# A change to a kernel

A Trainium2 kernel in raw Bass. Each change is traced through the code before it is run; then its result is given, and at the end why.

## The inputs

From the reference program:

~~~python
D_MODEL = 2048
BATCH = 1
SEQ = 256
DEPTH = 2
DEC_BATCH = 8
DEC_SEQ = 8
PAST_LEN = 2048
PAGE_SIZE = 128
M_HEADS = 8
M_DQK = D_MODEL // (2 * M_HEADS)
M_DV = D_MODEL // M_HEADS
M_CHUNK = 64
GATE_CAP = 15.0
H_DK = 128
H_HEADS = D_MODEL // H_DK
H_DV = D_MODEL // H_HEADS
H_FDIM = H_HEADS * H_DK
H_CHUNK = 32
FF_DIM = -(-8 * D_MODEL // (3 * 256)) * 256
N_MLSTM = (DEPTH + 1) // 2
N_HGRN = DEPTH // 2
M_IN = 2 * M_HEADS * M_DQK + 2 * M_HEADS * M_DV + 2 * M_HEADS
H_IN = 2 * H_FDIM + 2 * H_HEADS * H_DV
EPS = 1e-6
kernel_name = 'hybrid_mlstm_hgrn2_step'
_drawn_inputs = setup_inputs
def setup_inputs(seed: int = 0) -> dict:
    key = jax.random.key(seed)
    ks = jax.random.split(key, 24)
    nrm = jax.random.normal
    f32 = jnp.float32
    return {
        'x_prompt': nrm(ks[0], (BATCH, SEQ, D_MODEL), f32),
        'x_sample': nrm(ks[1], (DEC_BATCH, DEC_SEQ, D_MODEL), f32),
        'state_mlstm_C': 0.5 * nrm(ks[2], (N_MLSTM, DEC_BATCH, M_HEADS, M_DQK, M_DV), f32),
        'state_mlstm_n': jnp.abs(nrm(ks[3], (N_MLSTM, DEC_BATCH, M_HEADS, M_DQK), f32)),
        'state_mlstm_m': nrm(ks[4], (N_MLSTM, DEC_BATCH, M_HEADS), f32),
        'state_hgrn_S': 0.5 * nrm(ks[5], (N_HGRN, DEC_BATCH, H_HEADS, H_DK, H_DV), f32),
        'norm_mix_g': 1.0 + 0.02 * nrm(ks[6], (DEPTH, D_MODEL), f32),
        'norm_ffn_g': 1.0 + 0.02 * nrm(ks[7], (DEPTH, D_MODEL), f32),
        'norm_final_g': 1.0 + 0.02 * nrm(ks[8], (D_MODEL,), f32),
        'mlstm_w_in': nrm(ks[9], (N_MLSTM, D_MODEL, M_IN), f32) * D_MODEL ** -0.5,
        'mlstm_b_gates': jnp.concatenate([0.1 * nrm(ks[10], (N_MLSTM, M_HEADS), f32),
                                          3.0 + 3.0 * jax.random.uniform(ks[11], (N_MLSTM, M_HEADS), f32)], axis=-1),
        'mlstm_head_norm_g': 1.0 + 0.02 * nrm(ks[12], (N_MLSTM, M_HEADS * M_DV), f32),
        'mlstm_w_out': nrm(ks[13], (N_MLSTM, M_HEADS * M_DV, D_MODEL), f32) * (M_HEADS * M_DV) ** -0.5,
        'hgrn_w_in': nrm(ks[14], (N_HGRN, D_MODEL, H_IN), f32) * D_MODEL ** -0.5,
        'hgrn_lower_bounds': 0.1 * nrm(ks[15], (DEPTH, H_FDIM), f32),
        'hgrn_g_norm_g': 1.0 + 0.02 * nrm(ks[16], (N_HGRN, H_HEADS * H_DV), f32),
        'hgrn_w_out': nrm(ks[17], (N_HGRN, H_HEADS * H_DV, D_MODEL), f32) * (H_HEADS * H_DV) ** -0.5,
        'ffn_w_up': nrm(ks[18], (DEPTH, D_MODEL, 2 * FF_DIM), f32) * D_MODEL ** -0.5,
        'ffn_w_down': nrm(ks[19], (DEPTH, FF_DIM, D_MODEL), f32) * FF_DIM ** -0.5,
    }
def setup_inputs(seed=0):
    import zlib
    import numpy as np
    out = dict(_drawn_inputs(seed))
    spreads = {}
    factors = {'norm_final_g': 8.181,
     'mlstm_head_norm_g': 3.888,
     'hgrn_g_norm_g': 21.439,
     'norm_ffn_g': 2.93}
    for name, (base, spread) in spreads.items():
        noise = np.random.default_rng([zlib.crc32(name.encode()), seed]).standard_normal(out[name].shape)
        drawn = base * np.exp(spread * noise) if base else spread * noise
        out[name] = __import__('jax').numpy.asarray(drawn.astype(out[name].dtype))
    for name, factor in factors.items():
        out[name] = (out[name] * factor).astype(out[name].dtype)
    return out
~~~

## The kernel

This version passes the check below. Parts that the changes do not touch are left out, as marked.

~~~python
from contextlib import ExitStack
import concourse.bass as bass
from concourse import mybir
P = 128
D = 2048
KT = D // P
TP = 256
NB, TB = 8, 8
TS = NB * TB
T = TP + TS
ROW_GROUPS = 4
TW = T + TS
MH, MDV = 8, 256
# ... lines 14 to 20 left out
QK_SCALE = float(P) ** -0.5
# ... lines 22 to 29 left out
    def __init__(self, name, base, iters, per, k, ring, raw_before, weights, rows, columns, banks=2):
        self.name, self.base, self.iters, self.per, self.k = name, base, iters, per, k
        self.ring, self.raw_before, self.weights, self.rows, self.columns = ring, raw_before, weights, rows, columns
        self.banks = banks
        self.first_tile = 0
        self.end = base + iters * per
# ... lines 36 to 63 left out
def plan(w_m_in, w_m_out, w_h_in, w_h_out, w_up, w_down):
    phases, raw = [], [0, 0, 0, 0]
    def add(name, iters, per, k, weights, row0, columns, ring=4, banks=2):
        rows = weights.rearrange("(k p) m -> p k m", p=P)[:, row0:row0 + k, :]
# ... lines 68 to 79 left out
        for g, (first, n) in enumerate(GROUPS):
# ... lines 81 to 92 left out
def need(engine, semaphore, value):
    if not isinstance(value, int) or value > 0:
        engine.wait_ge(semaphore, value)
def trunk(nc, x_prompt, x_sample, C_in, n_in, m_in, S_in, norm_mix_g, norm_ffn_g, norm_final_g,
# ... lines 97 to 99 left out
    phases = plan(mlstm_w_in[0], mlstm_w_out[0], hgrn_w_in[0], hgrn_w_out[0],
                  [ffn_w_up[0], ffn_w_up[1]], [ffn_w_down[0], ffn_w_down[1]])
    by_name = {p.name: p for p in phases}
    with ExitStack() as ctx:
        ctx.enter_context(nc.allow_non_contiguous_dma(reason="64 stabilisers and 16 biases, one word each"))
        def sb(name, shape, dt=F32):
            return ctx.enter_context(nc.sbuf_tensor(name, shape, dt))
        def sem(name):
            return ctx.enter_context(nc.semaphore(name))
        x = sb("x", [P, KT, T])
        h_hi = sb("h_hi", [P, KT, T], F32R)
        h_lo = sb("h_lo", [P, KT, T], F32R)
        g_hi = sb("g_hi", [P, KT, T], F32R)
        g_lo = sb("g_lo", [P, KT, T], F32R)
# ... lines 114 to 116 left out
        ident = sb("ident", [P, P])
        ones = sb("ones", [P, P])
# ... lines 119 to 125 left out
        gains = sb("gains", [P, 7 * KT])
        bounds = sb("bounds", [P, 2, KT])
        rstd = sb("rstd", [P, T])
        rstd_cols = sb("rstd_cols", [P, 3])
        eps_col = sb("eps_col", [P, 1])
# ... lines 131 to 137 left out
        GAIN_MIX, GAIN_FFN, GAIN_FINAL, GAIN_M, GAIN_H = (0, KT), (2 * KT, 3 * KT), 4 * KT, 5 * KT, 6 * KT
# ... lines 139 to 176 left out
        x_tok = carve(3, D)
# ... lines 178 to 180 left out
        wg_raw = carve(KT, 2 * MH)
        sumsq = carve(T)
        square = carve(2, T)
# ... lines 184 to 187 left out
        row_pick, wg = carve(40), carve(KT, 2 * MH)
# ... lines 189 to 191 left out
        carve.at = 2 * TW + 2 * TW + 2 * T
# ... lines 193 to 240 left out
        y_tok = carve(3, D)
        y_T = carve(2, T)
        y_end = carve.at
        assert y_end <= ARENA - (TP + P + TS)
        bank = [ctx.enter_context(nc.psum_tensor(f"bank{i}", [P, 512], F32)) for i in range(8)]
        MX = bank[2:8]
        I_TURNED, K_TURNED, OLD = bank[2][:, 0:3 * P], bank[3][:, 0:3 * P], bank[7][:, 2 * P:3 * P]
        FAR_LEVEL, ACROSS = bank[4][:, 0:P], bank[5][:, 2 * P:3 * P]
# ... lines 249 to 254 stand in the diff
        NUMERATORS = (MX[2], MX[3], MX[5])
        M_TURNED = (MX[1], MX[4])
        NEW_C, NEW_S = (0, 2, 3, 5), (0, 1, 2, 3)
        raw_landed = [sem(f"raw_landed{i}") for i in range(4)]
        passed = sem("passed")
        hi_done, lo_done = sem("hi_done"), sem("lo_done")
        gemm_done, evac_done = sem("gemm_done"), sem("evac_done")
        X_PARTS = ((0, 2), (2, 6), (6, 11), (11, KT))
        x_landed = [sem(f"x_landed{i}") for i in range(len(X_PARTS))]
# ... lines 264 to 270 stand in the diff
        rows_hi, rows_ready = sem("rows_hi"), sem("rows_ready")
        gates_scaled, gates_capped, gates_summed, gates_exp = sem("gates_scaled"), sem("gates_capped"), sem("gates_summed"), sem("gates_exp")
        sq_cols_ready, sq_diag_ready = sem("sq_cols_ready"), sem("sq_diag_ready")
        rows_turned, rows_kept, m_stored = sem("rows_turned"), sem("rows_kept"), sem("m_stored")
        x_done, x_hi_done, x_sq_done, x_lo_done = sem("x_done"), sem("x_hi_done"), sem("x_sq_done"), sem("x_lo_done")
        sumsq_ready, sum_done, rstd_ready = sem("sumsq_ready"), sem("sum_done"), sem("rstd_ready")
        m_row, m_turned, m_kept, m_expo, m_weights = sem("m_row"), sem("m_turned"), sem("m_kept"), sem("m_expo"), sem("m_weights")
        m_den, m_ratio, m_oturned = sem("m_den"), sem("m_ratio"), sem("m_oturned")
        m_wk, m_vturned, m_vkept, m_qw = sem("m_wk"), sem("m_vturned"), sem("m_vkept"), sem("m_qw")
        m_scores, m_att, m_num, m_hs = sem("m_scores"), sem("m_att"), sem("m_num"), sem("m_hs")
        m_sq, m_sig, m_rstd, m_gated = sem("m_sq"), sem("m_sig"), sem("m_rstd"), sem("m_gated")
        m_new0, m_new1, m_vhalf = sem("m_new0"), sem("m_new1"), sem("m_vhalf")
        m_Cp, m_C0, m_C1 = sem("m_Cp"), sem("m_C0"), sem("m_C1")
        C_landed, C_stored = sem("C_landed"), sem("C_stored")
        n_turned, n_done, n_stored = sem("n_turned"), sem("n_done"), sem("n_stored")
        g_gsig, g_scaled = sem("g_gsig"), sem("g_scaled")
        g_fsig, g_f, g_logf = sem("g_fsig"), sem("g_f"), sem("g_logf")
        g_sums, g_exps = sem("g_sums"), sem("g_exps")
        g_diff, g_pairexp = [sem(f"g_diff{i}") for i in range(3)], [sem(f"g_pairexp{i}") for i in range(3)]
        g_pair, g_keys, g_turned, g_levels = sem("g_pair"), sem("g_keys"), sem("g_turned"), sem("g_levels")
        g_ikept, g_kkept, g_ihalf, g_o, g_rstd, g_oturned = (sem("g_" + n) for n in ("ikept", "kkept", "ihalf", "o", "rstd", "oturned"))
        g_Sp = sem("g_Sp")
        g_S, g_full, g_hi_done, g_gated = sem("g_S"), sem("g_full"), sem("g_hi_done"), sem("g_gated")
        S_landed, S_stored = sem("S_landed"), sem("S_stored")
# ... lines 295 to 300 stand in the diff
            sp.wait_ge(lo_done, 2 * (ph.base + s - 2))
            shape = 2 if ph.small(s) else ph.blocks(s)
            sp.dma_start(raw[:, ph.slot(s), 0:ph.blocks(s) * P].rearrange("p (k m) -> p k m", k=shape),
                         ph.source(s)).then_inc(raw_landed[ph.slot(s)], 16)
        def load_tile(sp, ph, it, s):
            n = ph.base + it * ph.per + s
            base, step = ph.columns[s]
            column = base + it * step if isinstance(it, int) else sp.snap(base + it * step)
            freed = n - 3 + 1
            need(sp, lo_done, 2 * freed if isinstance(it, int) else sp.snap(2 * freed))
            if not isinstance(it, int):
                apart(sp)
            sp.dma_start(raw[:, s % ph.ring, 0:ph.k * P].rearrange("p (k m) -> p k m", k=ph.k),
                         ph.rows[:, :, bass.ds(column, P)]).then_inc(raw_landed[s % ph.ring], 16)
        def half_of(ph, s, half):
            return slice(half * ph.blocks(s) * P // 2, (half + 1) * ph.blocks(s) * P // 2)
        def split_into(tiles, channels, ph, s):
            if ph.small(s):
                first = KT - 4 + 2 * (s % 2)
                return channels[:, first:first + 2, :].rearrange("p a t -> p (a t)")
            return tiles[:, s % 2, :]
        def split_high(act, ph, it, s):
            act.wait_ge(raw_landed[ph.slot(s)], ph.landed(it, s) * 16)
            need(act, gemm_done, ph.halves_freed(it, s))
            for half in range(2):
                part = half_of(ph, s, half)
                act.activation(split_into(w_hi, h_hi, ph, s)[:, part], raw[:, ph.slot(s), part], ACT.Copy).then_inc(hi_done, 1)
        def split_low(dve, ph, it, s, parts=(0, 1)):
            n = ph.base + it * ph.per + s
            for half in parts:
                part = half_of(ph, s, half)
                dve.wait_ge(hi_done, 2 * n + half + 1)
                dve.tensor_tensor(split_into(w_lo, h_lo, ph, s)[:, part], raw[:, ph.slot(s), part],
                                  split_into(w_hi, h_hi, ph, s)[:, part].bitcast(F32), ALU.subtract).then_inc(lo_done, 1)
        def product_steps(pe, ph, s, ks, hi, lo, before_k=None, b=None):
# ... lines 336 to 356 left out
        def products(pe, ph, it, s, hi, lo, before_k=None, b=None):
            n = ph.base + it * ph.per + s
            for half in range(2):
                pe.wait_ge(lo_done, 2 * n + half + 1)
                ks = range(half * ph.blocks(s) // 2, (half + 1) * ph.blocks(s) // 2)
                last = product_steps(pe, ph, s, ks, hi, lo, before_k, b)
            last.then_inc(gemm_done, 1)
        NORM_GAIN = (GAIN_MIX[0], GAIN_FFN[0], GAIN_MIX[1], GAIN_FFN[1], None)
        def x_tile_act(act, r, j, parity):
            act.wait_ge(x_done, r * KT + j + 1)
            apart(act)
            if NORM_GAIN[r] is not None:
                act.activation(h_hi[:, bass.ds(j, 1), :], x[:, bass.ds(j, 1), :], ACT.Copy,
                               scale=gains[:, bass.ds(NORM_GAIN[r] + j, 1)]).then_inc(x_hi_done, 1)
            need(act, sumsq_ready, r * KT + j - 1)
            apart(act)
            act.activation(square[:, parity, :], x[:, bass.ds(j, 1), :], ACT.Square).then_inc(x_sq_done, 1)
        def x_tile_dve(dve, r, j, parity, first):
# ... lines 375 to 386 left out
            if r == 4:
                need(dve, y_turned, j - 1)
                apart(dve)
                dve.tensor_scalar(y_T[:, parity:parity + 1, :], x[:, bass.ds(j, 1), :],
                                  gains[:, bass.ds(GAIN_FINAL + j, 1)], None, ALU.mult).then_inc(y_gained, 1)
        def norm_pe(pe, r):
            pe.wait_ge(sumsq_ready, (r + 1) * KT)
            pe.matmul(MX[5][:, 0:T], ones[:, :], sumsq, start=True, stop=True).then_inc(sum_done, 1)
        def norm_act(act, r, evacuated):
# ... lines 396 to 398 left out
            act.wait_ge(sum_done, r + 1)
            act.activation(rstd[:, :], MX[5][:, 0:T], ACT.Ln, scale=1.0 / D, bias=eps_col[:, :])
            act.drain()
            act.activation(rstd[:, :], rstd[:, :], ACT.Exp, scale=-0.5).then_inc(rstd_ready, 1)
        M_IN, M_OUT, H_IN, H_OUT = by_name["m_in"], by_name["m_out"], by_name["h_in"], by_name["h_out"]
        M_FIRST, H_FIRST = by_name["m_out_first"], by_name["h_out_first"]
# ... lines 405 to 411 left out
        @block.sync
        def _(sp):
            load_tile(sp, M_IN, 0, 0)
# ... lines 415 to 420 stand in the diff
                    for s in range(ph.per):
                        if ph is M_FIRST and ph.slot(s) == 3:
# ... lines 423 to 429 stand in the diff
                        for s in range(ph.per):
# ... lines 431 to 443 stand in the diff
            C_src, C_dst = C_in[0].rearrange("b h c v -> h c b v"), C_out[0].rearrange("b h c v -> h c b v")
            S_src, S_dst = S_in[0].rearrange("b h c v -> h c b v"), S_out[0].rearrange("b h c v -> h c b v")
            pool.memset(ones[:, :], 1.0)
            pool.drain()
            pool.affine_select(out=ident[:, :], in_=ones[:, :], pattern=[[-1, P]], compare_op=ALU.is_equal,
# ... lines 449 to 458 left out
            bias = mlstm_b_gates.rearrange("a (g h) -> g h a", g=2)
            pool.dma_start(gate_bias[0:MH, 0:1], bias[0]).then_inc(vectors_landed, 16)
            pool.dma_start(gate_bias[32:32 + MH, 0:1], bias[1]).then_inc(vectors_landed, 16)
# ... lines 462 to 524 left out
            def store_C(h):
                pool.wait_ge(m_C1, h + 1)
                apart(pool)
                at = h
# ... lines 529 to 542 left out
            def store_S(h):
                pool.wait_ge(g_S, h + 1)
                apart(pool)
                at = h
                pool.dma_start(S_dst[bass.ds(at, 1)], S).then_inc(S_stored, 16)
                pool.dma_start(S_prompt[0, 0, bass.ds(at, 1)], S_p).then_inc(S_stored, 16)
# ... lines 549 to 555 left out
        def _(act):
# ... lines 557 to 562 left out
            act.preload_act_table_set(EXP_LN_SET)
            split_high(act, M_IN, 0, 0)
            act.wait_ge(cols_kept, 1)
# ... lines 566 to 575 stand in the diff
                b, half = divmod(at, 2)
                last = act.activation(out, x_tok[:, b, half * D // 2:(half + 1) * D // 2], ACT.Square,
                                      accum_out=sq_cols[:, at:at + 1])
# ... lines 579 to 581 left out
            def gate_rows():
                act.wait_ge(gates_scaled, 1)
                for p0 in (0, 32):
                    act.activation(t_gate[p0:p0 + MH], z_gate[p0:p0 + MH], ACT.Tanh, scale=1.0 / CAP,
                                   bias=gate_bias[p0:p0 + MH, 1:2])
# ... lines 587 to 590 left out
                act.activation(t_gate[32:32 + MH], t_gate[32:32 + MH], ACT.Ln, bias=ones[32:32 + MH, 0:1]).then_inc(gates_capped, 1)
                act.wait_ge(lb_diff, 1)
                act.activation(bound_cols[:, 0:2, :], bound_cols[:, 0:2, :], ACT.Exp).then_inc(lb_exp, 1)
# ... lines 594 to 645 left out
            with act.Fori(1, MH) as it:
                m_body(it, it - 1)
            def keep_y(j, parity):
# ... lines 649 to 658 stand in the diff
                    split_high(act, ph, 0, s)
                    if s == 0 and first:
                        x_tile_act(act, r, first - 2, 0)
                        x_tile_act(act, r, first - 1, 1)
                    if s and r is not None:
# ... lines 664 to 676 stand in the diff
                    up, down = by_name[f"up{layer}{g}"], by_name[f"down{layer}{g}"]
                    pairs = layer * (FF // P) + first
                    def gate_sigmoid(it, s):
# ... lines 680 to 712 left out
            def pair_exps(h, i):
                act.wait_ge(g_diff[i], h + 1)
                for u in range(2):
                    l = LEVELS[2 * i + u]
                    first, second = halves(pairs[2 * i + u], l)
# ... lines 718 to 782 left out
            def h_end():
# ... lines 784 to 786 left out
                act.wait_ge(evac_done, H_IN.end)
# ... lines 788 to 794 left out
                h10(HH - 1)
            h_end()
            first_norms(H_FIRST, 3)
# ... lines 798 to 817 stand in the diff
            dve.memset(sq_cols, 0.0)
            dve.memset(row_pick, 0.0)
            dve.wait_ge(ones_ready, 1)
            dve.drain()
            for out, first in ((row_pick[:, 0:MH], 0), (row_pick[:, 32:32 + MH], MH)):
                dve.tensor_tensor(out, ident[:, first:first + MH], ident[:, 32 + first:32 + first + MH], ALU.add)
            for g in (2, 3):
# ... lines 825 to 849 stand in the diff
                                     accum_out=sq_cols[0:TS, 4:5])
            dve.wait_ge(gate_parts_done, 1)
            dve.tensor_copy(gate_parts, MX[0][:, 0:T]).then_inc(gate_parts_kept, 1)
# ... lines 853 to 956 left out
            def m_evac(h, s, b=None):
                dve.wait_ge(gemm_done, M_IN.base + 6 * h + s + 1)
                if s < 3:
                    out, scale = ((kT, QK_SCALE), (vT[:, 0, :], None), (vT[:, 1, :], None))[s]
# ... lines 961 to 965 left out
            def m1(h):
                need(dve, m_turned, h)
                dve.tensor_scalar(head_rows, ones[:, :], head_of_row[:, bass.ds(h, 1)], None, ALU.mult).then_inc(m_row, 1)
# ... lines 969 to 1084 left out
            def x_evac(ph, r, it, s):
                n = it * 4 + s
                j = ph.first_tile + n
                dve.wait_ge(gemm_done, ph.base + n + 1)
                add = dve.tensor_tensor(x[:, bass.ds(j, 1), :], x[:, bass.ds(j, 1), :],
                                        bank[s % ph.banks][:, 0:T].rearrange("p (a t) -> p a t", a=1), ALU.add)
                add.then_inc(evac_done, 1)
                if r is not None:
                    dve.wait_ge(evac_done, ph.base + n + 1)
                    dve.sem_inc(x_done, 1)
                    x_tile_dve(dve, r, j, s % 2, isinstance(j, int) and j == 0)
# ... lines 1096 to 1199 left out
            def h_evac(h, s):
# ... lines 1201 to 1203 left out
                else:
                    out, scale = ((hf, None), (hq, QK_SCALE), None, (hg, None))[s]
# ... lines 1206 to 1209 left out
            def pair_diffs(h, i):
                for u in range(2):
                    l = LEVELS[2 * i + u]
                    w = level_width(l)
                    A = hA[:, 0:w].rearrange("p (n r) -> p n r", r=2 * l)
# ... lines 1215 to 1217 left out
            def pair_factors(h, i):
                dve.wait_ge(g_pairexp[i], h + 1)
                for u in range(2):
                    l = LEVELS[2 * i + u]
                    w = level_width(l)
                    first, second = halves(pairs[2 * i + u], l)
# ... lines 1224 to 1247 left out
            def h4(h):
# ... lines 1249 to 1251 left out
                for cols, w in ((slice(0, TP), SEG), (slice(TP, T), TB)):
                    A, end = segment_ends(hA[:, cols], w)
# ... lines 1254 to 1297 left out
            def sample_S(h):
                for g in range(ROW_GROUPS):
                    for u in range(2):
                        b = sequence(g, u)
                        end = TP + b * TB + TB - 1
# ... lines 1303 to 1380 left out
                h10(HH - 1)
                sample_S(HH - 1)
            h_end()
# ... lines 1384 to 1398 stand in the diff
                for i in range(n):
                    pe.matmul(out[:, 0:T], zeros[:, 0:P], zeros, start=True, stop=True)
            pe.wait_ge(zeros_ready, 1)
            multiply_zeros(24, MX[0])
# ... lines 1403 to 1417 stand in the diff
                if j >= 5:
                    pe.wait_ge(x_lo_done, j - 4)
                    if j % 2:
# ... lines 1421 to 1431 stand in the diff
                pe.wait_ge(wg_ready, 1)
                pe.wait_ge(cols_kept, 1)
                pe.wait_ge(x_kept_dve, (end + 1) // 2)
                pe.wait_ge(x_kept_act, end // 2)
                for k in range(first, end):
                    last = pe.matmul(MX[0][32 * (k % 4):32 * (k % 4) + 2 * MH, 0:T], wg[:, k, :], x[:, k, :], start=(k < 4), stop=(k >= KT - 4),
# ... lines 1438 to 1445 stand in the diff
                if k == 11:
                    pe.wait_ge(sq_diag_ready, 1)
                    for b, n in enumerate((P, P, TS)):
                        last = pe.matmul(MX[5][:, b * P:b * P + n], ones[:, :], sq_diag[:, b * P:b * P + n], start=True, stop=True)
                    last.then_inc(sum_done, 1)
                    pe.wait_ge(vectors_landed, 80)
                    pe.wait_ge(gains_landed, 64)
# ... lines 1453 to 1459 stand in the diff
                    for b in range(3):
                        src = row[0:MH, b * P:(b + 1) * P]
                        last = pe.transpose(MX[1][:, which * 3 * MH + b * MH:which * 3 * MH + (b + 1) * MH],
                                            src, ident[0:MH, 0:MH])
                last.then_inc(rows_turned, 1)
            def turn(mx, src, inc=None):
                for b in range(3):
                    part = src[:, b * P:(b + 1) * P]
                    last = pe.transpose(MX[mx][:, b * P:(b + 1) * P], part, ident[:, :])
                return last
            def m1(h):
                pe.wait_ge(m_row, h + 1)
                need(pe, m_C0, h)
                pe.wait_ge(rows_ready, 1)
                pe.matmul(MX[0][:, 0:R_EM], head_rows, rows_main, start=True, stop=True)
                pe.wait_ge(evac_done, M_IN.base + 6 * h + 1)
                turn(2, kT).then_inc(m_turned, 1)
            def m3(h):
                pe.wait_ge(m_kept, h + 1)
                need(pe, m_C1, h)
                pe.wait_ge(evac_done, M_IN.base + 6 * h + 3)
# ... lines 1481 to 1505 left out
            def m5(h):
# ... lines 1507 to 1512 left out
                pe.matmul(MX[5][:, 0:MDV + 1], att[:, TP + P:], v_tok[:, 2, :], start=False, stop=True,
                          skip_group_check=True).then_inc(m_num, 1)
# ... lines 1515 to 1531 left out
            def m_body(it, before):
                for s in range(6):
# ... lines 1534 to 1536 left out
                    if s == 4:
                        m3(it)
                    if s in (1, 4, 5):
                        {1: m1, 4: m4, 5: m5}[s](it)
# ... lines 1541 to 1548 stand in the diff
            m5(0)
            with pe.Fori(1, MH) as it:
                m_body(it, it - 1)
# ... lines 1552 to 1569 stand in the diff
                    def x_ready(k):
                        pe.wait_ge(x_lo_done, r_in * KT + k + 1)
                    for s in range(4):
                        products(pe, up, 0, s, h_hi, h_lo, x_ready if g == 0 and s == 0 else None)
# ... lines 1574 to 1673 left out
            def last_heads(tile, k):
                at = (tile, k)
# ... lines 1676 to 1685 left out
            for s in range(4):
                if s == 1:
                    pe.wait_ge(evac_done, H_FIRST.base)
                products(pe, H_FIRST, 0, s, g_hi, g_lo, lambda k: last_heads(s, k), s % 2)
# ... lines 1690 to 1699 stand in the diff
        "hgrn_lower_bounds", "hgrn_g_norm_g", "hgrn_w_out", "ffn_w_up", "ffn_w_down"]
_OUTS = [(1, TP, D), (NB, TB, D), (1, 1, MH, P, MDV), (1, 1, MH, P), (1, 1, MH), (1, 1, HH, P, P),
         (1, NB, MH, P, MDV), (1, NB, MH, P), (1, NB, MH), (1, NB, HH, P, P)]
# ... lines 1703 to 1718 left out
~~~

## The check

Each version is built for the chip and then run in the instruction-level simulator with its race detector on. The run must end, and the outputs must be finite and agree with the reference within bounds. A version can fail by a data race, a semaphore race, a deadlock, NaN or inf, wrong values, a read of memory that it has not written, or a refusal by the build. The simulator fills memory that was never written with NaN and refuses most reads of bytes that still belong to an earlier tile. The race detector takes semaphore waits and drains, with what follows from them, as order. Queue order serves between TensorE's matmuls and transposes, except in the row-tile case below; on another engine it does not order a compute instruction's write after an earlier compute instruction's read, whatever the distance. It also counts as data races, when nothing orders them, two engines on one PSUM bank and 32-partition quadrant, reads included; two matmuls from different row tiles of one tiling mode into one bank and quadrant; and two Pool instructions in which different Q7 cores both read or both write the same 16 partitions, the cores being counted from each operand's start partition. A wait on an engine's compute instruction covers its earlier compute instructions. Most reads of SBUF or PSUM bytes last written under another tensor's name are refused, padding included.

## Change 1, to the kernel above

~~~diff
--- before.py
+++ after.py
@@ -249,6 +249,7 @@
         LEVEL = [bank[4][:, c:c + w] for c, w in ((128, 64), (192, 64), (256, 64), (320, 96), (416, 96))]
         LEVEL += [bank[5][:, c:c + 96] for c in (0, 96)]
         TURNED = bank[3:8]
+        LATE_COPIES = (12, 13, 14, 15)
         squares_out = [v[:, 7:14, :].rearrange("p a t -> p (a t)")[:, half * D // 2:(half + 1) * D // 2]
                        for v in (g_hi, g_lo) for half in range(2)]
         zeros = g_hi[:, 2, :]
@@ -264,7 +265,7 @@
         mix_landed, gains_landed, vectors_landed, wg_landed = (sem(n + "_landed") for n in ("mix", "gains", "vectors", "wg"))
         ones_ready, consts_ready, masks_ready = sem("ones_ready"), sem("consts_ready"), sem("masks_ready")
         x_turned, cols_turned, cols_kept = sem("x_turned"), sem("cols_turned"), sem("cols_kept")
-        zeros_ready, wg_ready = sem("zeros_ready"), sem("wg_ready")
+        zeros_ready, pad_ready, wg_ready = sem("zeros_ready"), sem("pad_ready"), sem("wg_ready")
         x_kept_dve, x_kept_act = sem("x_kept_dve"), sem("x_kept_act")
         lb_diff, lb_exp = sem("lb_diff"), sem("lb_exp")
         gate_parts_done, gate_parts_kept, gates_done = sem("gate_parts_done"), sem("gate_parts_kept"), sem("gates_done")
@@ -295,6 +296,9 @@
         f_a, f_sig_done, f_hidden = sem("f_a"), sem("f_sig_done"), sem("f_hidden")
         y_gained, y_turned, y_kept = sem("y_gained"), sem("y_turned"), sem("y_kept")
         y_scaled_dve, y_scaled_act, y_stored = sem("y_scaled_dve"), sem("y_scaled_act"), sem("y_stored")
+        def sample_half(j):
+            half = j // (KT // 2)
+            return slice(half * TS, (half + 1) * TS), (j % (KT // 2)) * P
         def apart(engine):
             engine.sem_inc(passed, 1)
         def load_first(sp, ph, s):
@@ -415,6 +419,7 @@
             for q, (j0, j1) in enumerate(X_PARTS):
                 for b, (src, n) in enumerate(x_sources):
                     sp.dma_start(x_tok[0:n, b, j0 * P:j1 * P], src[:, j0 * P:j1 * P]).then_inc(x_landed[q], 16)
+            load_tile(sp, M_IN, 0, 1)
             sp.dma_start(wg_raw, mlstm_w_in[0].rearrange("(k p) m -> p k m", p=P)[:, :, 3 * D:3 * D + 2 * MH]).then_inc(wg_landed, 16)
             for ph in phases:
                 if ph is M_FIRST or ph is H_FIRST:
@@ -423,7 +428,7 @@
                             sp.wait_ge(C_stored, MH * 32)
                         load_first(sp, ph, s)
                     continue
-                for s in range(1 if ph is M_IN else 0, ph.per):
+                for s in range(2 if ph is M_IN else 0, ph.per):
                     load_tile(sp, ph, 0, s)
                 if ph.iters > 1:
                     with sp.Fori(1, ph.iters) as it:
@@ -431,13 +436,10 @@
                             load_tile(sp, ph, it, s)
             for part in range(2):
                 c = slice(part * D // 2, (part + 1) * D // 2)
-                for b, (dst, n) in enumerate(((y_prompt[0, 0:P, :], P), (y_prompt[0, P:TP, :], P),
-                                              (y_sample.rearrange("a b d -> (a b) d"), TS))):
-                    if b == 1:
-                        sp.wait_ge(y_scaled_act, part + 1)
-                    else:
-                        sp.wait_ge(y_scaled_dve, 2 * part + (1 if b == 0 else 2))
-                    sp.dma_start(dst[:, c], y_tok[0:n, b, c]).then_inc(y_stored, 16)
+                sp.wait_ge(y_scaled_dve, part + 1)
+                sp.dma_start(y_prompt[0, 0:P, c], y_tok[:, 0, c]).then_inc(y_stored, 16)
+            sp.wait_ge(y_scaled_dve, 3)
+            sp.dma_start(y_sample.rearrange("a b d -> (a b) d")[:, 0:D // 2], y_tok[0:TS, 2, 0:D // 2]).then_inc(y_stored, 16)
             sp.wait_ge(y_stored, 96)
         @block.gpsimd
         def _(pool):
@@ -566,10 +568,13 @@
             for j in range(KT):
                 act.wait_ge(x_turned, j + 1)
                 act.activation(h_hi[:, j, :], TURNED[j % 5][:, 0:T], ACT.Copy, scale=gains[:, j:j + 1]).then_inc(x_hi_done, 1)
-                if j % 2:
+                if j % 2 and j not in LATE_COPIES:
                     act.activation(x[:, j, :], TURNED[j % 5][:, 0:T], ACT.Copy).then_inc(x_kept_act, 1)
             act.sem_inc(x_sq_done, KT)
             split_high(act, M_IN, 0, 1)
+            act.wait_ge(x_lo_done, KT)
+            for j in (13, 15):
+                act.activation(x[:, j, :], TURNED[j % 5][:, 0:T], ACT.Copy).then_inc(x_kept_act, 1)
             for q in range(len(X_PARTS)):
                 act.wait_ge(x_landed[q], 48)
             for at, out in enumerate(squares_out):
@@ -649,10 +654,9 @@
                 act.wait_ge(y_turned, j + 1)
                 apart(act)
                 tile = MX[parity]
-                at = j * P if isinstance(j, int) else act.snap(j * P)
-                act.activation(y_tok[:, 0:2, bass.ds(at, P)], tile[:, 0:TP].rearrange("p (b c) -> p b c", b=2), ACT.Copy)
-                act.activation(y_tok[0:TS, 2:3, bass.ds(at, P)],
-                               tile[0:TS, TP:TP + P].rearrange("p (b c) -> p b c", b=1), ACT.Copy).then_inc(y_kept, 1)
+                act.activation(y_tok[:, 0:2, j * P:(j + 1) * P], tile[:, 0:TP].rearrange("p (b c) -> p b c", b=2), ACT.Copy)
+                rows, at = sample_half(j)
+                act.activation(y_tok[rows, 2, at:at + P], tile[rows, TP:TP + P], ACT.Copy).then_inc(y_kept, 1)
             def x_phase(ph, r):
                 first = ph.first_tile
                 for s in range(4):
@@ -664,13 +668,18 @@
                         x_tile_act(act, r, first + s - 1, (s - 1) % 2)
                     if s > 1 and r == 4:
                         keep_y(s - 2, s % 2)
+                if r == 4:
+                    for it in range(1, ph.iters):
+                        for s in range(4):
+                            split_high(act, ph, it, s)
+                            x_tile_act(act, r, it * 4 + s - 1, (s - 1) % 2)
+                            keep_y(it * 4 + s - 2, s % 2)
+                    return
                 with act.Fori(1, ph.iters) as it:
                     for s in range(4):
                         split_high(act, ph, it, s)
                         if r is not None:
                             x_tile_act(act, r, first + it * 4 + s - 1, (s - 1) % 2)
-                        if r == 4:
-                            keep_y(it * 4 + s - 2, s % 2)
             def ffn(layer, r_in, r_out):
                 pairs = 0
                 for g, (first, n) in enumerate(GROUPS):
@@ -798,20 +807,21 @@
             x_phase(H_OUT, 3)
             ffn(1, 3, 4)
             act.preload_act_table_set(EXP_LN_SET)
+            keep_y(KT - 2, (KT - 2) % 2)
             x_tile_act(act, 4, KT - 1, (KT - 1) % 2)
-            keep_y(KT - 2, (KT - 2) % 2)
             act.wait_ge(sum_done, 5)
-            for p0, cols in ((P, slice(0, 2)), (TS, slice(2, 3))):
-                act.activation(rstd_cols[0:p0, cols], MX[4][0:p0, cols], ACT.Ln, scale=1.0 / D, bias=eps_col[0:p0, :])
+            act.activation(rstd_cols[:, :], MX[4][:, 0:3], ACT.Ln, scale=1.0 / D, bias=eps_col[:, :])
             act.drain()
-            for p0, cols in ((P, slice(0, 2)), (TS, slice(2, 3))):
-                last = act.activation(rstd_cols[0:p0, cols], rstd_cols[0:p0, cols], ACT.Exp, scale=-0.5)
-            last.then_inc(rstd_ready, 1)
+            act.activation(rstd_cols[:, :], rstd_cols[:, :], ACT.Exp, scale=-0.5).then_inc(rstd_ready, 1)
             keep_y(KT - 1, (KT - 1) % 2)
             act.drain()
             for part in range(2):
                 c = slice(part * D // 2, (part + 1) * D // 2)
                 act.activation(y_tok[:, 1, c], y_tok[:, 1, c], ACT.Copy, scale=rstd_cols[:, 1:2]).then_inc(y_scaled_act, 1)
+                act.wait_ge(y_scaled_act, part + 1)
+                act.dma_start(y_prompt[0, P:TP, c], y_tok[:, 1, c]).then_inc(y_stored, 16)
+            act.wait_ge(y_scaled_dve, 3)
+            act.dma_start(y_sample.rearrange("a b d -> (a b) d")[:, D // 2:D], y_tok[TS:P, 2, 0:D // 2]).then_inc(y_stored, 16)
         @block.vector
         def _(dve):
             dve.memset(zeros.bitcast(F32), 0.0).then_inc(zeros_ready, 1)
@@ -825,25 +835,29 @@
                 dve.drain()
                 for out, first in ((row_pick[:, 0:MH], 32 * g), (row_pick[:, 32:32 + MH], 32 * g + MH)):
                     dve.tensor_tensor(out, out, ident[:, first:first + MH], ALU.add)
+            dve.memset(x_tok[TS:P, 2, :], 0.0).then_inc(pad_ready, 1)
             dve.wait_ge(cols_turned, 1)
             dve.tensor_copy(gains[:, 0:2 * KT], bank[2][:, 0:2 * KT]).then_inc(cols_kept, 1)
             dve.drain()
             split_low(dve, M_IN, 0, 0)
             for j in range(KT):
                 dve.wait_ge(x_hi_done, j + 1)
-                need(dve, x_kept_act, (j + 1) // 2)
+                if j not in LATE_COPIES:
+                    need(dve, x_kept_act, (j + 1) // 2)
                 dve.scalar_tensor_tensor(h_lo[:, j, :], TURNED[j % 5][:, 0:T], gains[:, j:j + 1], h_hi[:, j, :].bitcast(F32),
                                          ALU.mult, ALU.subtract).then_inc(x_lo_done, 1)
-                if j % 2 == 0:
+                if j % 2 == 0 and j not in LATE_COPIES:
                     dve.tensor_copy(x[:, j, :], TURNED[j % 5][:, 0:T]).then_inc(x_kept_dve, 1)
-                if j == 13:
-                    dve.wait_ge(wg_landed, 16)
-                    dve.tensor_tensor(wg, wg_raw,
-                                      gains[:, 0:KT].rearrange("p (k a) -> p k a", a=1).to_broadcast((P, KT, 2 * MH)),
-                                      ALU.mult).then_inc(wg_ready, 1)
+            dve.sem_inc(sumsq_ready, KT)
+            split_low(dve, M_IN, 0, 1, (0,))
+            for j in (12, 14):
+                dve.tensor_copy(x[:, j, :], TURNED[j % 5][:, 0:T]).then_inc(x_kept_dve, 1)
+            split_low(dve, M_IN, 0, 1, (1,))
+            dve.wait_ge(wg_landed, 16)
+            dve.tensor_tensor(wg, wg_raw, gains[:, 0:KT].rearrange("p (k a) -> p k a", a=1).to_broadcast((P, KT, 2 * MH)),
+                              ALU.mult).then_inc(wg_ready, 1)
+            dve.wait_ge(x_kept_act, KT // 2)
             dve.sem_inc(x_done, KT)
-            dve.sem_inc(sumsq_ready, KT)
-            split_low(dve, M_IN, 0, 1)
             for q in range(len(X_PARTS)):
                 dve.wait_ge(x_landed[q], 48)
             dve.scalar_tensor_tensor(raw[0:TS, 3, :], x_tok[0:TS, 2, :], 1.0, x_tok[0:TS, 2, :], ALU.mult, ALU.mult,
@@ -1384,15 +1398,18 @@
             first_rest(H_FIRST, 3, (MX[4], MX[5], MX[0], MX[1]))
             x_phase(H_OUT, 3, {})
             ffn(1, 3, H_OUT)
-            x_evac(by_name["down12"], 4, 3, 3)
+            x_evac(by_name["down12"], None, 3, 3)
+            dve.wait_ge(evac_done, phases[-1].end)
+            dve.sem_inc(x_done, 1)
+            dve.wait_ge(y_turned, KT - 2)
+            dve.tensor_scalar(y_T[:, 1, :], x[:, KT - 1, :], gains[:, GAIN_FINAL + KT - 1:GAIN_FINAL + KT], None,
+                              ALU.mult).then_inc(y_gained, 1)
             dve.wait_ge(rstd_ready, 5)
-            for part in range(2):
+            for b, part in ((0, 0), (0, 1), (2, 0)):
                 c = slice(part * D // 2, (part + 1) * D // 2)
                 if part == 1:
                     dve.wait_ge(y_kept, KT)
-                for b, n in ((0, P), (2, TS)):
-                    dve.tensor_scalar(y_tok[0:n, b, c], y_tok[0:n, b, c], rstd_cols[0:n, b:b + 1], None,
-                                      ALU.mult).then_inc(y_scaled_dve, 1)
+                dve.tensor_scalar(y_tok[:, b, c], y_tok[:, b, c], rstd_cols[:, b:b + 1], None, ALU.mult).then_inc(y_scaled_dve, 1)
         @block.tensor
         def _(pe):
             def multiply_zeros(n, out):
@@ -1403,15 +1420,14 @@
             pe.wait_ge(ones_ready, 1)
             pe.wait_ge(mix_landed, 16)
             pe.transpose(bank[2][:, 0:2 * KT], vec_rows[0:2 * KT], ident[0:2 * KT, 0:2 * KT]).then_inc(cols_turned, 1)
-            multiply_zeros(16, bank[1])
+            multiply_zeros(10, bank[1])
+            pe.wait_ge(pad_ready, 1)
             def first_tile_step(k):
                 if k % (KT // 2) == 0:
                     pe.wait_ge(lo_done, 2 * k // KT + 1)
                 pe.wait_ge(x_lo_done, k + 1)
                 return product_steps(pe, M_IN, 0, (k,), h_hi, h_lo)
-            for j in range(KT):
-                if j == X_PARTS[1][0]:
-                    multiply_zeros(8, bank[1])
+            def turn_channels(j):
                 for q, (j0, j1) in enumerate(X_PARTS):
                     if j == j0:
                         pe.wait_ge(x_landed[q], 48)
@@ -1421,11 +1437,17 @@
                         pe.wait_ge(x_kept_dve, (j - 5) // 2 + 1)
                     else:
                         pe.wait_ge(x_kept_act, (j - 4) // 2)
-                for b, n in enumerate((P, P, TS)):
-                    last = pe.transpose(TURNED[j % 5][:, b * P:b * P + n], x_tok[0:n, b, j * P:(j + 1) * P], ident[0:n, 0:n])
+                for b in range(3):
+                    last = pe.transpose(TURNED[j % 5][:, b * P:(b + 1) * P], x_tok[:, b, j * P:(j + 1) * P], ident[:, :])
                 last.then_inc(x_turned, 1)
-                if j >= 2:
+            for j in range(0, KT, 2):
+                if j == X_PARTS[1][0]:
+                    multiply_zeros(3, bank[1])
+                turn_channels(j)
+                turn_channels(j + 1)
+                if j:
                     first_tile_step(j - 2)
+                    first_tile_step(j - 1)
             first_tile_step(KT - 2)
             first_tile_step(KT - 1).then_inc(gemm_done, 1)
             def gate_products(first, end):
@@ -1438,8 +1460,8 @@
                                      skip_group_check=True)
                 return last
             def beside_second_tile(k):
-                if k == 4:
-                    gate_products(12, KT).then_inc(gate_parts_done, 1)
+                if k == 5:
+                    gate_products(0, KT).then_inc(gate_parts_done, 1)
                 if k == 9:
                     pe.wait_ge(gate_parts_kept, 1)
                     pe.matmul(MX[0][0:40, 0:T], row_pick, gate_parts, start=True, stop=True).then_inc(gates_done, 1)
@@ -1453,7 +1475,6 @@
                     pe.transpose(bank[3][:, 0:2 * KT], bound_rows, ident[0:2 * KT, 0:2 * KT])
                     pe.transpose(bank[3][:, 2 * KT:2 * KT + TS], n_rows, ident[0:TS, 0:TS])
                     pe.transpose(bank[3][:, P:P + 7 * KT], vec_rows, ident[0:7 * KT, 0:7 * KT]).then_inc(cols_turned, 1)
-            gate_products(0, 12)
             def rows_to_columns():
                 pe.wait_ge(gates_exp, 1)
                 for which, row in ((0, row_a), (1, row_w), (2, rows8[:, R_EM:])):
@@ -1541,8 +1562,8 @@
             products(pe, M_IN, 0, 1, h_hi, h_lo, beside_second_tile)
             products(pe, M_IN, 0, 2, h_hi, h_lo, None, 6)
             pe.wait_ge(evac_done, 2)
-            products(pe, M_IN, 0, 3, h_hi, h_lo, lambda k: rows_to_columns() if k == 12 else None)
-            products(pe, M_IN, 0, 4, h_hi, h_lo, lambda k: m1(0) if k == 4 else None)
+            products(pe, M_IN, 0, 3, h_hi, h_lo, lambda k: rows_to_columns() if k == 14 else None)
+            products(pe, M_IN, 0, 4, h_hi, h_lo, lambda k: m1(0) if k == 6 else None)
             m3(0)
             m4(0)
             products(pe, M_IN, 0, 5, h_hi, h_lo)
@@ -1552,18 +1573,24 @@
             def turn_y(j, parity):
                 pe.wait_ge(y_gained, j + 1)
                 need(pe, y_kept, j - 1)
-                for b, n in enumerate((P, P, TS)):
-                    last = pe.transpose(MX[parity][0:n, b * P:(b + 1) * P], y_T[:, parity, b * P:b * P + n], ident[:, :])
-                last.then_inc(y_turned, 1)
+                for b in range(2):
+                    pe.transpose(MX[parity][:, b * P:(b + 1) * P], y_T[:, parity, b * P:(b + 1) * P], ident[:, :])
+                rows, _ = sample_half(j)
+                pe.transpose(MX[parity][0:rows.stop, TP:TP + P], y_T[:, parity, T - rows.stop:T], ident[:, :]).then_inc(y_turned, 1)
             def x_phase(ph, before_k, first_tile=0):
                 def between(it, s):
                     if ph is phases[-1]:
                         return lambda k: turn_y(it * 4 + s - 1, (s - 1) % 2) if k == 8 else None
                 for s in range(first_tile, 4):
                     products(pe, ph, 0, s, g_hi, g_lo, before_k if s == 0 else between(0, s))
+                if ph is phases[-1]:
+                    for it in range(1, ph.iters):
+                        for s in range(4):
+                            products(pe, ph, it, s, g_hi, g_lo, between(it, s))
+                    return
                 with pe.Fori(1, ph.iters) as it:
                     for s in range(4):
-                        products(pe, ph, it, s, g_hi, g_lo, between(it, s))
+                        products(pe, ph, it, s, g_hi, g_lo)
             def ffn(layer, r_in):
                 for g, (first, n) in enumerate(GROUPS):
                     up, down = by_name[f"up{layer}{g}"], by_name[f"down{layer}{g}"]
@@ -1690,10 +1717,18 @@
             first_rest(H_FIRST, g_gated, g_S, HH, [MX[i][:, 0:T] for i in (4, 5, 0, 1)])
             x_phase(H_OUT, None)
             ffn(1, 3)
-            pe.wait_ge(sumsq_ready, 5 * KT)
-            for b, n in enumerate((P, P, TS)):
-                last = pe.matmul(MX[4][0:n, b:b + 1], sumsq[:, b * P:b * P + n], ones[:, 0:1], start=True, stop=True)
-            last.then_inc(sum_done, 1)
+            def sums_of(squares, first):
+                for b in range(2):
+                    pe.matmul(MX[4][:, b:b + 1], squares[:, b * P:(b + 1) * P], ones[:, 0:1], start=first and b == 0,
+                              stop=not first, skip_group_check=True)
+                for half in range(2):
+                    rows, _ = sample_half(half * KT // 2)
+                    last = pe.matmul(MX[4][rows, 2:3], squares[:, TP:T], ones[:, 0:1], start=False, stop=not first, skip_group_check=True)
+                return last
+            pe.wait_ge(sumsq_ready, 5 * KT - 1)
+            sums_of(sumsq, True)
+            pe.wait_ge(x_sq_done, 5 * KT)
+            sums_of(square[:, 1, :], False).then_inc(sum_done, 1)
             turn_y(KT - 1, 1)
 _INS = ["x_prompt", "x_sample", "state_mlstm_C", "state_mlstm_n", "state_mlstm_m", "state_hgrn_S", "norm_mix_g",
         "norm_ffn_g", "norm_final_g", "mlstm_w_in", "mlstm_b_gates", "mlstm_head_norm_g", "mlstm_w_out", "hgrn_w_in",
~~~

### Trace

1. Hunks in order.
 - Adds `LATE_COPIES`, `pad_ready` and `sample_half` (j<8: rows 0:64, j>=8: rows 64:128, column (j%8)*128).
 - SP: tile 1 of M_IN is loaded before `wg_raw`. The final stores use new `y_scaled_dve` counts.
 - ACT head: x copies 13 and 15 come after `x_lo_done` 16.
 - `keep_y` is static and packs the sample rows. `x_phase` is unrolled for r == 4. At the end `keep_y(14)` precedes `x_tile_act(15)`; `rstd_cols` is full width; three DMAs are issued from ACT.
 - DVE head: pad memset of `x_tok[64:128, 2]`; copies 12 and 14 and the `wg` product are later; `sem_inc`s move.
 - DVE tail: tile 15 adds no square; three scalings.
 - PE head: paired `turn_channels`, 128-row transposes, all gate products at k == 5; calls move from k 12 to 14 and from 4 to 6.
 - PE tail: `turn_y` uses `rows.stop`, the last phase is unrolled, sums go in two rounds into MX[4].

2. Pad. Who writes `x_tok[64:128, 2, :]` before PE reads it? `dve.memset(x_tok[TS:P, 2, :], 0.0).then_inc(pad_ready, 1)` does, and PE has `pe.wait_ge(pad_ready, 1)` before any `turn_channels`. The DMA writes rows 0:64 only. DVE reaches the memset after `ones_ready`, with no PE dependence. The output occupies columns 256:384 of a 512-word bank and readers take 0:320. The bytes carry the same arena name. The full carve list is left out; the printed lines show no other early user of these rows.

3. PE pairing, by hand. j=0: turns 0 and 1. j=2: turns 2 and 3, steps 0 and 1. j=4: turn 4; turn 5 waits `x_lo_done` 1 and `x_kept_dve` 1; then steps 2 and 3. j=10: turn 11 meets `j0 == 11` and waits the fourth part; step 8 waits `lo_done` 2. j=14: turn 14 reuses bank 7 after `x_kept_act` 5 (copy 9); turn 15 reuses bank 3 after `x_lo_done` 11 and `x_kept_dve` 6 (copy 10). All six DVE copies 0 to 10 are still in the loop. Of PE, ACT and DVE need only `x_turned` there, so no cycle forms.

4. Late copies: can ACT and DVE meet in one bank? Tiles 12, 13, 14, 15 lie in banks 5, 6, 7, 3. In the loop DVE reads the bank of a late tile j only after `x_hi_done` j+1, and ACT has then left it. At j=11 the retained `need` waits for 6 ACT copies. ACT's late reads follow `act.wait_ge(x_lo_done, KT)`, so every DVE subtraction is over; they use banks 6 and 3, while DVE's use 5 and 7. The banks are disjoint.

5. Does PE overwrite those banks early? Tile 1 is summed in bank 1. `gate_products(0, KT)` at k == 5 waits `x_kept_dve` 8 (6+2) and `x_kept_act` 8 (6+2), before MX[5] and bank 3 are written at k == 11 and before tile 2 goes to bank 6. The waits removed with `gate_products(0, 12)` (`wg_ready`, `cols_kept`) stand in the remaining call. Four quadrants of bank 2 each start at k<4, with sums running to 12..15: every quadrant begins with its own start.

6. Deadlock at k == 5? PE waits `wg_ready`. DVE gets there through `split_low` halves 0 and 1 (`hi_done` 3 and 4), supplied by `split_high(act, M_IN, 0, 1)` before ACT's new wait; then `wg_landed`. Neither needs PE progress beyond the turns. Load 1 has freed = -1, hence no wait. `dve.wait_ge(x_kept_act, KT // 2)` asks 8, which ACT supplies after its wait for `x_lo_done` 16, and DVE has issued those 16 increments before this wait. It also replaces the loop's last need, so later DVE accesses to odd x tiles remain ordered.

7. The moved `sem_inc(sumsq_ready, KT)` yields 16 before any printed wait for a later round, and `x_done` still reaches 16. The k shifts 12 to 14 and 4 to 6 stay inside one half, so no `lo_done` wait is crossed.

8. Unrolled last phase. PE at it=1, s=0: `turn_y(3, 1)`; at it=3, s=3: `turn_y(14, 0)`. ACT at it=1, s=0: x tile 3, `keep_y(2, 0)`; at it=3, s=3: x tile 14, `keep_y(13, 1)`. Parity equals j%2 throughout. `sample_half` gets integers only, since the PE and ACT loops over this phase are Python ones. The bodies of `landed` and `halves_freed` are left out; both already receive integers at it=0.

9. Sample turning. j=3: `y_T[:, 1, 256:320]` goes to MX[1][0:64, 256:384]. j=9: rows 64:128, source 192:320, giving 128 output rows, of which 64:128 are tokens 256:320. `keep_y` copies these to `y_tok[64:128, 2, 128:256]`. Input and output start at the same partition, and 64 is legal. The final stores send rows 0:64 to channels 0:1024 and rows 64:128 to 1024:2048, matching.

10. Tail ordering. Does `keep_y(14)` before `x_tile_act(15)` lock? It needs `y_turned` 15, made at k == 8 of the last product from `y_gained` 15; tile 14's square was issued by ACT at it=3, s=3. It closes. DVE tile 15: `evac_done` reaches base+16 = `end`, then `x_done` 80. It waits `y_turned` 14, so `turn_y(13)` has released `y_T[:, 1]`, and writes `y_gained` 16. `x_tile_act(15, 1)` waits `x_done` 80 and `sumsq_ready` 78.

11. Sums. PE waits `sumsq_ready` 79 (tile 15 is not added), then `x_sq_done` 80 for `square[:, 1, :]`, the parity of tile 15. The add in `x_tile_dve` is left out, but the `j - 1` need fits one increment per tile. In the Trainium skill's PSUM page a start clears the written bits of the bank over the quadrants written, and a later matmul overwrites where they are clear. Column 0 starts over 128 partitions; columns 1 and 2 then overwrite their own columns. Column 2's second half covers quadrants 2 and 3, apart from the first. The second round has no start, so it adds everywhere. Could the half-1 matmul disturb half 0? Its quadrants differ, so no. ACT reads MX[4][:, 0:3], all written, after `sum_done` 5; both row halves of column 2 hold the sample sums.

12. Scaling. DVE (0,0) needs tiles 0..7, covered by `rstd_ready` 5, which follows `keep_y(14)`. (0,1) waits `y_kept` 16, and (2,0) follows it, covering columns 896:1024 of rows 64:128. SP waits 1, 2, 3; ACT waits 3 for its sample store and its own `y_scaled_act` for block 1. Stores: three from SP and three from ACT, 6*16 = 96, so `sp.wait_ge(y_stored, 96)` needs all of them. DMA from ACT is a permitted hardware queue. ACT's `drain` stands between Ln and Exp, and again before scaling.

13. Weighing: no step ended in a fault. The riskiest new access is the split accumulation in MX[4]; the single start over all four quadrants and the wait for `x_sq_done` 80 close it. Next come the late bank reads, closed by `x_lo_done` 16 and the two counts of 8. Left-out arena and helper lines keep some doubt. The forecast is a pass.

Verdict before the run: it passes the check (chance of passing: 85 in 100).

### Result

The version passed the check. It also gave the right result on a Trainium2 chip.

## Why change 1 passed

A near version was refused by the build:

~~~text
AssertionError: matmul: the stationary operand (lhsT) lowers to [[9392, 128], [0, 2], [1, 64]], which must be a [K, M] pattern with exactly one free dimension (got 3 dims including the partition dim); slice or rearrange lhsT so its free dims merge (the compiler back end: "RHS AP can only have one free dimension")
  line 1725, in kernel: trunk(nc, *args)
  line 1398, in trunk: @block.tensor
  line 1705, in _: pe.matmul(MX[4][:, 2:3], samples_twice, ones[:, 0:1], start=True, stop=True).then_inc(sum_done, 1)
~~~

From that version to this one (the hunks that bear on the fault; 17 others are left out):

~~~diff
--- before.py
+++ after.py
@@ -1699,9 +1718,16 @@
             x_phase(H_OUT, None)
             ffn(1, 3)
-            pe.wait_ge(sumsq_ready, 5 * KT)
-            for b in range(2):
-                pe.matmul(MX[4][:, b:b + 1], sumsq[:, b * P:(b + 1) * P], ones[:, 0:1], start=True, stop=True)
-            samples_twice = sumsq[:, TP:T].rearrange("p (a t) -> p a t", a=1).to_broadcast((P, 2, TS))
-            pe.matmul(MX[4][:, 2:3], samples_twice, ones[:, 0:1], start=True, stop=True).then_inc(sum_done, 1)
+            def sums_of(squares, first):
+                for b in range(2):
+                    pe.matmul(MX[4][:, b:b + 1], squares[:, b * P:(b + 1) * P], ones[:, 0:1], start=first and b == 0,
+                              stop=not first, skip_group_check=True)
+                for half in range(2):
+                    rows, _ = sample_half(half * KT // 2)
+                    last = pe.matmul(MX[4][rows, 2:3], squares[:, TP:T], ones[:, 0:1], start=False, stop=not first, skip_group_check=True)
+                return last
+            pe.wait_ge(sumsq_ready, 5 * KT - 1)
+            sums_of(sumsq, True)
+            pe.wait_ge(x_sq_done, 5 * KT)
+            sums_of(square[:, 1, :], False).then_inc(sum_done, 1)
             turn_y(KT - 1, 1)
 _INS = ["x_prompt", "x_sample", "state_mlstm_C", "state_mlstm_n", "state_mlstm_m", "state_hgrn_S", "norm_mix_g",
~~~

The tightest place is column 2 of `MX[4]`, the sample sums, which must appear on partitions 0 to 63 and again on 64 to 127. The near version tried this with one matmul whose stationary operand was `samples_twice`. Its `to_broadcast((P, 2, TS))` gives the message's `[[9392, 128], [0, 2], [1, 64]]`. A step of 0 beside a step of 1 cannot merge into one free dimension, so the build refused it. That rule comes from the message.

The passing version calls `pe.matmul(MX[4][rows, 2:3], squares[:, TP:T], ones[:, 0:1], start=False, stop=not first, skip_group_check=True)` twice in each round. Each stationary operand has one free dimension of 64, and `sample_half` places the outputs at rows 0:64 and 64:128.

The start flags also hold. `start=first and b == 0` clears the written bits of the bank over all four quadrants once. Columns 1 and 2 then overwrite on their first write, by the Trainium skill's PSUM page, and the second round, with no start, adds to all three columns. `pe.wait_ge(sumsq_ready, 5 * KT - 1)` covers tiles up to 14 and `pe.wait_ge(x_sq_done, 5 * KT)` covers tile 15's square. A start on each column would clear bits the second round needs (not run).

The trace in hindsight. The forecast was right. Step 11 decided it: one start over 128 partitions, separate quadrants for the two sample halves, and waits of 79 and 80, all of which recount. It judged the flags and waits but did not test the operand shape, `squares[:, TP:T]`, which is the point where the near version was refused; the shape is legal. Step 2 rested partly on the left-out carve list, step 5 on left-out `product_steps` for the bank of tile 1, step 8 on left-out `landed` and `halves_freed`, and step 11 on the left-out add in `x_tile_dve`. The pass in the simulator settles those for the checker, and the correct chip result agrees.

To carry over. When a matmul must repeat its result on a second group of partitions, check that the stationary operand lowers to the partition dimension and one free dimension; a step-0 repeat beside a step of 1 does not. When such sums are split into rounds in one bank, check that only the first matmul over those quadrants has the start.
